# A change to a kernel

A Trainium2 kernel in Tile for eight cores. Each change is traced through the code before it is run; then its result is given, and at the end why.

## The inputs

From the reference program:

~~~python
D_MODEL = 2048
BATCH = 1
SEQ = 512
DEPTH = 1
N_META = 16
CHUNK = 64
BLOCK = 128
PAD = BLOCK - N_META
CONV_W = 4
EPS = 1e-6
NEG = -1e30
DN_HEADS = 6
DN_DK = 128
DN_DV = 128
GLA_HEADS = 5
GLA_DK = 64
GLA_DV = 128
GLA_RANK = 16
GLA_NORMALIZER = 16.0
FOX_HEADS = 5
FOX_D = 128
DN_W = DN_HEADS * DN_DV
DN_KW = DN_HEADS * DN_DK
GLA_KW = GLA_HEADS * GLA_DK
GLA_W = GLA_HEADS * GLA_DV
FOX_W = FOX_HEADS * FOX_D
MIX_W = DN_W + GLA_W + FOX_W
DN_CONV_CH = 2 * DN_KW + DN_W
COL_SIZES = (DN_KW, DN_KW, DN_W, DN_W, DN_HEADS, DN_HEADS,
             GLA_KW, GLA_KW, GLA_W, GLA_W, GLA_RANK,
             FOX_W, FOX_W, FOX_W, FOX_W, FOX_HEADS)
IN_COLS = sum(COL_SIZES)
kernel_name = 'hymba_style_deltanet_gla_fox_hybrid'
_drawn_inputs = setup_float32
def setup_float32(seed: int = 0) -> dict:
    key = jax.random.key(0)
    ks = jax.random.split(key, 16)
    f32 = jnp.float32
    x = jax.random.normal(ks[0], (BATCH, SEQ, D_MODEL), f32)
    meta_tokens = jax.random.normal(ks[1], (N_META, D_MODEL), f32)
    norm_w = 1.0 + 0.02 * jax.random.normal(ks[2], (DEPTH, D_MODEL), f32)
    w_in = jax.random.normal(ks[3], (DEPTH, D_MODEL, IN_COLS), f32) * D_MODEL ** -0.5
    conv_w = jax.random.normal(ks[4], (DEPTH, CONV_W, DN_CONV_CH), f32) * CONV_W ** -0.5
    a_log = jnp.log(jax.random.uniform(ks[5], (DEPTH, DN_HEADS), f32, 1.0, 16.0))
    dt = jnp.exp(jax.random.uniform(ks[6], (DEPTH, DN_HEADS), f32, math.log(1e-3), math.log(1e-1)))
    dt_bias = dt + jnp.log(-jnp.expm1(-dt))
    dn_norm_w = 1.0 + 0.02 * jax.random.normal(ks[7], (DEPTH, DN_DV), f32)
    w_gk2 = jax.random.normal(ks[8], (DEPTH, GLA_RANK, GLA_KW), f32) * GLA_RANK ** -0.5
    b_gk = 0.1 * jax.random.normal(ks[9], (DEPTH, GLA_KW), f32)
    gla_norm_w = 1.0 + 0.02 * jax.random.normal(ks[10], (DEPTH, GLA_DV), f32)
    b_f = 2.0 + 0.5 * jax.random.normal(ks[11], (DEPTH, FOX_HEADS), f32)
    w_out = jax.random.normal(ks[12], (DEPTH, MIX_W, D_MODEL), f32) * (MIX_W ** -0.5) * (2 * DEPTH) ** -0.5
    final_norm_w = 1.0 + 0.02 * jax.random.normal(ks[13], (D_MODEL,), f32)
    return {'x': x, 'meta_tokens': meta_tokens, 'norm_w': norm_w, 'w_in': w_in, 'conv_w': conv_w,
            'a_log': a_log, 'dt_bias': dt_bias, 'dn_norm_w': dn_norm_w, 'w_gk2': w_gk2,
            'b_gk': b_gk, 'gla_norm_w': gla_norm_w, 'b_f': b_f, 'w_out': w_out,
            'final_norm_w': final_norm_w}
def setup_float32(seed=0):
    import zlib
    import numpy as np
    out = dict(_drawn_inputs(seed))
    spreads = {}
    factors = {'norm_w': 4.449,
     'a_log': 4.117,
     'dn_norm_w': 8.0,
     'b_gk': 5.891,
     'gla_norm_w': 8.0,
     'b_f': 4.113,
     'final_norm_w': 2.774}
    for name, (base, spread) in spreads.items():
        noise = np.random.default_rng([zlib.crc32(name.encode()), seed]).standard_normal(out[name].shape)
        drawn = base * np.exp(spread * noise) if base else spread * noise
        out[name] = jnp.asarray(drawn.astype(out[name].dtype))
    for name, factor in factors.items():
        out[name] = (out[name] * factor).astype(out[name].dtype)
    return out
def setup_inputs():
    return {k: jnp.asarray(v).astype(jnp.bfloat16) for k, v in setup_float32(0).items()}
~~~

## The kernel

This version passes the check below. Parts that the changes do not touch are left out, as marked.

~~~python
import concourse.bass as bass
from concourse import mybir
from concourse.replica_groups import get_cc_xor_peer_info
BF = mybir.dt.bfloat16
F32 = mybir.dt.float32
A = mybir.AluOpType
AF = mybir.ActivationFunctionType
GROUPS = [list(range(8))]
NM = 16
T = 528
KT = 16
EPS = 1e-6
C_DQ, C_DK, C_DV, C_DZ, C_DB, C_DA = 0, 768, 1536, 2304, 3072, 3078
C_GQ, C_GK, C_GV, C_GZ, C_GL = 3084, 3404, 3724, 4364, 5004
C_FQ, C_FK, C_FV, C_FZ, C_FF = 5020, 5660, 6300, 6940, 7580
def input_shard_spec():
    return {"w_out": (None, None, ("core_a", "core_b", "hbm"))}
def bc(ap, shape):
    while len(ap.shape) < len(shape):
        ap = ap.unsqueeze(len(ap.shape))
    return ap.to_broadcast(shape)
def dsl(s, n):
    return slice(s, s + n) if isinstance(s, int) else bass.ds(s, n)
def mid_bc(ap, n):
    p, f = ap.shape
    return ap.unsqueeze(1).to_broadcast([p, n, f])
class K:
    def __init__(self, tc, ins, outs):
        self.tc, self.nc, self.ins, self.outs = tc, tc.nc, ins, outs
    def pt(self, tag, shape, dt=F32):
        return self.ps.tile(shape, dt, name=tag, bufs={"p": 2, "g": 2, "d": 3}[tag])
    def m0_init(self, pool):
        nc = self.nc
        self.m0t = self.ps.tile([128, 512], F32, name="m0")
        self.m0o = 0
        z = self.zeros
        for _ in range(4):
            nc.tensor.matmul(self.m0t[:], z[:, 0:128], z[:], start=True, stop=True)
    def m0(self, n, rows=128):
        o = self.m0o
        self.m0o += n
        assert self.m0o <= 512
        return self.m0t[0:rows, o:o + n]
    def mm0(self, out, lhsT, rhs):
        self.nc.tensor.matmul(out, lhsT, rhs, start=False, stop=True, skip_group_check=True)
    def constants(self, pool):
        nc = self.nc
        c = self.c = {}
        def sel(name, dtype, op, pattern_step=-1, base=0, ch=1):
            t = pool.tile([128, 128], dtype, name=name)
            nc.gpsimd.affine_select(
                t[:], c["one_f" if dtype == F32 else "one_b"][:], pattern=[[pattern_step, 128]],
                compare_op=op, fill=0.0, base=base, channel_multiplier=ch)
            c[name] = t
            return t
        for nm, dt in (("one_b", BF), ("one_f", F32)):
            c[nm] = pool.tile([128, 128], dt, name=nm)
            nc.gpsimd.memset(c[nm][:], 1.0)
            sel("id_b" if dt == BF else "id_f", dt, A.is_equal)
        c["eps"] = pool.tile([128, 1], F32, name="eps")
        nc.gpsimd.memset(c["eps"][:], EPS)
        self.pool_loads()
        sg = c["seg16"] = pool.tile([128, NM], F32, name="seg16")
# ... lines 64 to 70 left out
        bd = pool.tile([128, 128], BF, name="bd")
# ... lines 72 to 74 left out
        c["sld_b"] = pool.tile([128, 128], BF, name="sld_b")
        c["slo_b"] = pool.tile([128, 128], BF, name="slo_b")
        nc.gpsimd.tensor_tensor(c["sld_b"][:], c["sl_b"][:], bd[:], A.mult)
        nc.gpsimd.tensor_tensor(c["slo_b"][:], c["sl_b"][:], c["sld_b"][:], A.subtract)
    def static_loads(self, top):
        nc, ins = self.nc, self.ins
        xf = top.tile([128, 4, 2304], BF, name="xfin")
        self.xnat = xf[:, :, 0:2048]
        self.fin = [xf[:, t, :].rearrange("p (r c) -> p r c", r=8) for t in range(4)]
        raw = self.raw = top.tile([74, 128], BF, name="praw")
        rawn = self.rawn = top.tile([16, 128], BF, name="prawn")
        self.mt = top.tile([NM, 2048], BF, name="mt")
        self.mtf = top.tile([128, 256], BF, name="mtf")
        g = self.gp = top.tile([128, 17], BF, name="gp")
        self.w2all = top.tile([17, 320], BF, name="w2all")
# ... lines 90 to 97 left out
    def pool_loads(self):
        nc, ins, g = self.nc, self.ins, self.gp
        for o, n, nm in ((0, 6, "dt_bias"), (6, 6, "a_log"), (12, 5, "b_f")):
            nc.gpsimd.dma_start(out=g[:, o:o + n], in_=ins[nm][0].partition_broadcast(128))
        nc.gpsimd.dma_start(out=self.w2all[0:16, :], in_=ins["w_gk2"][0])
        nc.gpsimd.dma_start(out=self.w2all[16:17, :], in_=ins["b_gk"][:, :])
    def norm_cols(self, pool):
        nc = self.nc
        ps = self.pt("d", [128, 16], BF)
        nc.tensor.transpose(ps[:], self.rawn[:], self.c["id_b"][0:16, 0:16])
        self.nwc = pool.tile([128, 16], F32, name="nwc")
        nc.vector.tensor_copy(self.nwc[:], ps[:])
    def conv_cols(self, pool):
        nc = self.nc
        ps = self.pt("d", [128, 74], BF)
        nc.tensor.transpose(ps[:], self.raw[:], self.c["id_b"][0:74, 0:74])
        self.pc = pool.tile([128, 74], F32, name="pcols")
        nc.vector.tensor_copy(self.pc[:], ps[:])
        self.hw = self.pc[:, 72:74]
    def param_late(self, pool):
        self.gpf = pool.tile([128, 17], F32, name="gpf")
        self.nc.vector.tensor_copy(self.gpf[:], self.gp[:])
    def x_dma(self, c):
        x = self.ins["x"][0].rearrange("(t p) d -> p t d", p=128)
        self.nc.sync.dma_start(out=self.xnat[:, :, 512 * c:512 * c + 512], in_=x[:, :, 512 * c:512 * c + 512])
    def begin(self, pool):
        self.spool = pool
        self.hT = pool.tile([128, KT, T], BF, name="hT")
        self.rb = pool.tile([128, T], F32, name="rb")
        self.rcol = pool.tile([128, 5], F32, name="rcol")
        self.ssq = pool.tile([128, 4, 2], F32, name="ssq")
        self.mss = pool.tile([128, 1], F32, name="mss")
        self.nc.vector.memset(self.rcol[:, 4:5], 0.0)
        self.sqj = [pool.tile([128, 1024], BF, name=f"sqj{i}") for i in range(2)]
        self.m0_init(pool)
        self.norm_cols(pool)
    def meta_h(self):
        nc, c = self.nc, self.c
        pmt = self.pt("d", [128, KT, NM], BF)
        for k in range(KT):
            nc.tensor.transpose(pmt[:, k, :], self.mt[:, 128 * k:128 * k + 128], c["id_b"][0:NM, 0:NM])
        nc.vector.tensor_tensor(self.hT[:, :, 0:NM], pmt[:], bc(self.nwc[:, 0:KT], [128, KT, NM]), A.mult)
    def meta_sumsq(self):
        nc = self.nc
        nc.vector.scalar_tensor_tensor(self.sqj[0][:, 0:256], self.mtf[:], 1.0, self.mtf[:], A.mult, A.mult, accum_out=self.mss[:])
        h2 = self.xnat[:, 3, 1024:2048]
        nc.vector.scalar_tensor_tensor(self.sqj[0][:], h2, 1.0, h2, A.mult, A.mult, accum_out=self.ssq[:, 3, 1:2])
    def x_block(self, k):
        nc = self.nc
        ps = self.pt("d", [128, 4, 128], BF)
        for t in range(4):
            nc.tensor.transpose(ps[:, t, :], self.xnat[:, t, 128 * k:128 * k + 128], self.c["id_b"][:])
        psv = ps[:].rearrange("p a b -> p (a b)")
        nc.vector.tensor_scalar(self.hT[:, k, NM:T], psv, self.nwc[:, k:k + 1], None, A.mult)
    def x_sumsq(self, h):
        nc = self.nc
        sl = slice(1024 * h, 1024 * h + 1024)
        for t in range(4 - h):
            nc.scalar.activation(self.sqj[1][:], self.xnat[:, t, sl], AF.Square, accum_out=self.ssq[:, t, h:h + 1])
# ... lines 157 to 174 left out
    def wtile(self, pool, name, cols):
        t = pool.tile([128, KT, sum(n for _, n in cols)], BF, name=name)
        return t, cols
    def wpart(self, wt, eng, k0=0, k1=KT):
        t, cols = wt
        w = self.ins["w_in"][0].rearrange("(k p) c -> p k c", p=128)
        o = 0
        for s, n in cols:
            src = w[:, k0:k1, s:s + n] if isinstance(s, int) else w[:, k0:k1, bass.ds(s, n)]
            eng.dma_start(out=t[:, k0:k1, o:o + n], in_=src)
            o += n
    def wload(self, pool, name, cols, eng):
        wt = self.wtile(pool, name, cols)
        self.wpart(wt, eng)
        return wt[0]
    def hidden(self, pool, wk, wsm, nsm, h=None, hB=None):
        wd = None
        with self.tc.manual_schedule(engines={mybir.EngineType.PE, mybir.EngineType.DVE, mybir.EngineType.Activation}):
# ... lines 193 to 202 left out
            self.sst = pool.tile([128, 5], F32, name="sstot")
# ... lines 204 to 207 left out
            if hB is not None:
                self.w2 = pool.tile([17, 128], BF, name="w2")
# ... lines 210 to 214 left out
    def proj_small_mm(self, wsm, nsm):
        m = self.m0(5 * nsm).rearrange("p (t c) -> p t c", t=5)
        for t in range(5):
            lo = NM + 128 * t if t < 4 else 0
            for k in range(KT):
                self.mm0(m[:, t, :], self.hT[:, k, lo:lo + 128], wsm[:, k, :])
        return m
    def proj_small(self, m, nsm):
        nc = self.nc
        sm = self.spool.tile([128, 5, nsm], F32, name="sm")
        nc.gpsimd.memset(sm[:, 4, :], 0.0)
        nc.vector.tensor_tensor(sm[:, 0:4, :], m[:, 0:4, :], bc(self.rcol[:, 0:4], [128, 4, nsm]), A.mult)
        nc.vector.tensor_scalar(sm[0:NM, 4, :], m[0:NM, 4, :], self.rcol[0:NM, 4:5], None, A.mult)
        return sm
    def proj_T(self, w, meta=True):
        nc = self.nc
        ps = self.pt("p", [128, 512])
        pm = self.m0(NM) if meta else None
        for k in range(KT):
            nc.tensor.matmul(ps[:], w[:, k, :], self.hT[:, k, NM:T], start=k == 0, stop=k == KT - 1)
            if meta:
                self.mm0(pm, w[:, k, :], self.hT[:, k, 0:NM])
        return ps, pm
    def proj_tok(self, w, off, dst):
        nc = self.nc
        pm = self.m0(NM)
        for k in range(KT):
            self.mm0(pm, w[:, k, off:off + 128], self.hT[:, k, 0:NM])
        vm = self.spool.tile([128, NM], BF, name="vmT", bufs=2)
        nc.vector.tensor_tensor(vm[:], pm, self.rb[:, 0:NM], A.mult)
        pv = self.pt("g", [NM, 128], BF)
        nc.tensor.transpose(pv[:], vm[:], self.c["id_b"][:])
        nc.scalar.copy(dst[0:NM, 4, :], pv[:])
        for h in range(2):
            ps = self.pt("p", [128, 2, 128])
            for i in range(2):
                lo = NM + 256 * h + 128 * i
                for k in range(KT):
                    nc.tensor.matmul(ps[:, i, :], self.hT[:, k, lo:lo + 128], w[:, k, off:off + 128],
                                     start=k == 0 and i == 0, stop=k == KT - 1, skip_group_check=True)
            nc.vector.tensor_tensor(dst[:, 2 * h:2 * h + 2, :], ps[:], bc(self.rcol[:, 2 * h:2 * h + 2], [128, 2, 128]), A.mult)
    def evict_T(self, dst_m, dst_x, pr):
        nc = self.nc
        ps, pm = pr
        nc.vector.tensor_tensor(dst_x, ps[:], self.rb[:, NM:T], A.mult)
        if dst_m is not None:
            nc.vector.tensor_tensor(dst_m, pm, self.rb[:, 0:NM], A.mult)
    def sigmoid(self, pool, z, n):
        nc = self.nc
        e = pool.tile([128, n], F32, name="silu_e", bufs=2)
        nc.scalar.activation(e[:], z, AF.Exp, scale=-1.0)
        nc.scalar.activation(e[:], e[:], AF.Ln, bias=1.0)
        sg = pool.tile([128, n], BF, name="silu_s", bufs=2)
        nc.scalar.activation(sg[:], e[:], AF.Exp, scale=-1.0)
        return sg
    def zgate(self, pool, w, name):
        nc = self.nc
        pr = self.proj_T(w, meta=False)
        z = pool.tile([128, 512], BF, name="zraw", bufs=2)
        self.evict_T(None, z[:], pr)
        nc.vector.tensor_scalar(z[:], z[:], -40.0, None, A.max)
        sg = self.sigmoid(pool, z[:], 512)
        s = pool.tile([128, 512], BF, name=name)
        nc.vector.tensor_tensor(s[:], z[:], sg[:], A.mult)
        return s
    def zgate_parts(self, pool, w, on, og):
        nc = self.nc
        for h, (o, n) in enumerate(((0, 256), (256, 128), (384, 128))):
            cs = slice(o, o + n)
            xs = slice(NM + o, NM + o + n)
            ps = self.pt("p", [128, n])
            for k in range(KT):
                nc.tensor.matmul(ps[:], w[:, k, :], self.hT[:, k, xs], start=k == 0, stop=k == KT - 1)
            z = pool.tile([128, n], BF, name=f"zh{h}")
            nc.vector.tensor_tensor(z[:], ps[:], self.rb[:, xs], A.mult)
            nc.vector.tensor_scalar(z[:], z[:], -40.0, None, A.max)
            sg = self.sigmoid(pool, z[:], n)
            nc.vector.tensor_tensor(z[:], z[:], on[:, cs], A.mult)
            nc.vector.tensor_tensor(og[:, cs], z[:], sg[:], A.mult)
    def zpart(self, pool, w, pid):
        nc = self.nc
        sl = dsl(pid * 64 + NM, 64)
        ps = self.pt("g", [128, 64])
        for k in range(KT):
            nc.tensor.matmul(ps[:], w[:, k, :], self.hT[:, k, sl], start=k == 0, stop=k == KT - 1)
        z = pool.tile([128, 64], BF, name="zpr")
        nc.vector.tensor_tensor(z[:], ps[:], self.rb[:, sl], A.mult)
        nc.vector.tensor_scalar(z[:], z[:], -40.0, None, A.max)
        sg = self.sigmoid(pool, z[:], 64)
        nc.gpsimd.tensor_tensor(self.zs[:], z[:], sg[:], A.mult)
    def softplus(self, pool, out, u, shape, tag):
        nc = self.nc
        t = pool.tile(shape, F32, name=tag)
        nc.vector.scalar_tensor_tensor(t[:], u, -1.0, u, A.mult, A.min)
        nc.scalar.activation(t[:], t[:], AF.Exp)
        nc.scalar.activation(t[:], t[:], AF.Ln, bias=1.0)
        nc.vector.scalar_tensor_tensor(out, u, 0.0, t[:], A.max, A.add)
    def out_norm(self, pool, po, wcol, tag, name):
        nc, c = self.nc, self.c
        o2 = pool.tile([128, 512], BF, name="o2")
        nc.scalar.activation(o2[:], po, AF.Square)
        ss = self.pt(tag, [128, 512])
        nc.tensor.matmul(ss[:], c["one_b"][:], o2[:], start=True, stop=True)
        rs = pool.tile([128, 512], F32, name="ors")
        nc.scalar.activation(rs[:], ss[:], AF.Ln, scale=1.0 / 128, bias=c["eps"][:])
        rsb = pool.tile([128, 512], BF, name="orsb")
        nc.scalar.activation(rsb[:], rs[:], AF.Exp, scale=-0.5)
        tt = pool.tile([128, 512], BF, name="on" + name)
        nc.vector.scalar_tensor_tensor(tt[:], po, wcol, rsb[:], A.mult, A.mult)
        return tt
    def dn_pre(self, pool, pr):
        nc = self.nc
        pre = pool.tile([128, 3 + T], BF, name="dnpre", bufs=2)
        nc.vector.memset(pre[:, 0:3], 0.0)
        self.evict_T(pre[:, 3:3 + NM], pre[:, 3 + NM:3 + T], pr)
        return pre
    def dn_conv(self, pool, pre, wd, name, meta=True):
# ... lines 332 to 335 left out
        y = pool.tile([128, T], BF, name="dny", bufs=2)
# ... lines 337 to 344 left out
        dst = pool.tile([128, T], BF, name=name)
        nc.vector.tensor_tensor(dst[:, lo:T], y[:, lo:T], sg[:], A.mult)
        return dst
    def dn_gates(self, pool, sm, h, dt_c, alog_c):
        nc, c = self.nc, self.c
        ea = pool.tile([128, 1], F32, name="ea")
        nc.scalar.activation(ea[:], alog_c, AF.Exp)
        nc.vector.tensor_scalar(ea[:], ea[:], -1.0, None, A.mult)
        u = pool.tile([128, 5, 2], F32, name="dgu")
        nc.vector.tensor_scalar(u[:, :, 0:1], sm[:, :, dsl(h, 1)], -1.0, None, A.mult)
        nc.vector.tensor_scalar(u[:, :, 1:2], sm[:, :, dsl(h + 6, 1)], dt_c, None, A.add)
        sp = pool.tile([128, 5, 2], F32, name="dgsp")
        self.softplus(pool, sp[:], u[:], [128, 5, 2], "dgt")
        beta = pool.tile([128, 5], F32, name="dgbeta")
        nc.scalar.activation(beta[:], sp[:, :, 0], AF.Exp, scale=-1.0)
        la = pool.tile([128, 5], F32, name="dgla")
        nc.vector.tensor_scalar(la[:], sp[:, :, 1], ea[:], None, A.mult)
        m16 = pool.tile([128, 1], F32, name="dgm16")
# ... lines 363 to 368 left out
        eg = pool.tile([128, 3, 5], F32, name="dgeg")
        nc.scalar.activation(eg[:], pc, AF.Exp)
        sl = pool.tile([128, 5, 128], F32, name="dgsl")
# ... lines 372 to 378 left out
        E = pool.tile([128, 4, 128], BF, name="dgE")
        nc.scalar.activation(E[:], pd[:], AF.Exp)
        Em = pool.tile([NM, NM], BF, name="dgEm")
        nc.scalar.activation(Em[:], pdm, AF.Exp)
        Ei = pool.tile([128, 4, 128], BF, name="dgEi")
        Ed = pool.tile([128, 4, 128], BF, name="dgEd")
        Eo = pool.tile([128, 4, 128], BF, name="dgEo")
# ... lines 386 to 390 left out
    def dn_inverse(self, pool, kT):
        nc, c, g = self.nc, self.c, self.dg
        X = slice(NM, T)
        idb = c["id_b"]
        PT = lambda dt=F32, n=128: self.pt("d", [128, 4, n], dt)
        k2 = pool.tile([128, T], BF, name="dk2")
# ... lines 397 to 401 left out
        rk = pool.tile([128, 5], F32, name="drk")
        nc.scalar.activation(rk[:], pn, AF.Ln, bias=c["eps"][:])
        nc.scalar.activation(rk[:], rk[:], AF.Exp, scale=-0.5)
        c1 = pool.tile([128, 5], F32, name="dc1")
        c2 = pool.tile([128, 5], F32, name="dc2")
        cw = pool.tile([128, 5], F32, name="dcw")
        nc.vector.tensor_tensor(c1[:], g["beta"][:], rk[:], A.mult)
        nc.vector.tensor_tensor(c2[:], c1[:], rk[:], A.mult)
        def ch(t):
            return slice(NM + 128 * t, NM + 128 * t + 128)
# ... lines 412 to 414 left out
        Ld = pool.tile([128, 4, 128], BF, name="dLd")
        Lo = pool.tile([128, 4, 128], BF, name="dLo")
# ... lines 417 to 422 left out
        Lm = pool.tile([NM, NM], BF, name="dLm")
        nc.vector.scalar_tensor_tensor(Lm[:], pkm, c2[0:NM, 4:5], g["Em"][:], A.mult, A.mult)
        def transp(src, name, eng=0, dst=None):
            p = PT(BF)
            for t in range(4):
                nc.tensor.transpose(p[:, t, :], src[:, t, :], idb[:])
            d = pool.tile([128, 4, 128], BF, name=name)
            (nc.vector.tensor_copy if eng == 0 else nc.scalar.copy)(d[:], p[:])
            return d
        def mm4(l, r, ident=False):
            p = PT()
            for t in range(4):
                nc.tensor.matmul(p[:, t, :], l[:, t, :], r[:, t, :], start=True, stop=not ident)
                if ident:
                    nc.tensor.matmul(p[:, t, :], idb[:], r[:, t, :], start=False, stop=True)
            return p
        def ev(p, name, eng):
            d = pool.tile([128, 4, 128], BF, name=name)
            (nc.vector.tensor_copy if eng == 0 else nc.scalar.copy)(d[:], p[:])
            return d
        def addev(p, n, name):
            d = pool.tile([128, 4, 128], BF, name=name)
            nc.vector.tensor_tensor(d[:], p[:], n[:], A.add)
            return d
        Ud = transp(Ld, "dUd", 1)
        Uo = transp(Lo, "dUo", 1)
        N = pool.tile([128, 4, 128], BF, name="dN0")
        nc.vector.tensor_tensor(N[:], mid_bc(idb[:], 4), Ud[:], A.subtract)
        P, Q = Ud, Ld
        for s in range(4):
# ... lines 453 to 456 left out
            Q = ev(pq, f"dQ{s}", 1)
            if not last:
                P = ev(pp, f"dP{s}", 1)
            N = addev(mm4(Q, N), N, f"dN{s + 1}")
        NT = transp(N, "dNT", 1)
        Z = ev(mm4(NT, Uo), "dZ", 1)
        ZT = ev(mm4(Uo, NT), "dZT", 0)
# ... lines 464 to 466 left out
        N6 = pool.tile([128, 4, 128], BF, name="dN6")
        nc.vector.tensor_tensor(N6[:], N5[:], pn_[:], A.subtract)
        def mmm(l, r):
            p = self.pt("g", [NM, NM])[:]
            nc.tensor.matmul(p, l, r, start=True, stop=True)
            return p
        def evm(p, name):
            d = pool.tile([NM, NM], BF, name=name)
            nc.scalar.copy(d[:], p)
            return d
        Um = evm(mmm(Lm[:], idb[0:NM, 0:NM]), "dUm")
        Nm = pool.tile([NM, NM], BF, name="dNm0")
        nc.vector.tensor_tensor(Nm[:], idb[0:NM, 0:NM], Um[:], A.subtract)
        P, Q = Um, Lm
        for s in range(3):
# ... lines 482 to 486 left out
            if not last:
                P = evm(pp, f"dPm{s}")
            Q = Q2
            pn_ = mmm(Q[:], Nm[:])
            N2 = pool.tile([NM, NM], BF, name=f"dNm{s + 1}")
# ... lines 492 to 494 left out
    def dn_out(self, pool, qT, kT, vT, inv):
        nc, c, g = self.nc, self.c, self.dg
        X = slice(NM, T)
        idb = c["id_b"]
        N6, Nm, rk, c1, c2, cw = inv
        PT = lambda dt=F32, n=128: self.pt("d", [128, 4, n], dt)
        def ch(t):
            return slice(NM + 128 * t, NM + 128 * t + 128)
        def transp(src, name, eng=0):
            p = PT(BF)
            for t in range(4):
                nc.tensor.transpose(p[:, t, :], src[:, t, :], idb[:])
            d = pool.tile([128, 4, 128], BF, name=name)
            (nc.vector.tensor_copy if eng == 0 else nc.scalar.copy)(d[:], p[:])
            return d
        q2 = pool.tile([128, 512], BF, name="dq2")
# ... lines 511 to 514 left out
        rq = pool.tile([128, 4], F32, name="drq")
# ... lines 516 to 518 left out
        rqe = pool.tile([128, 4], F32, name="drqe")
        nc.vector.scalar_tensor_tensor(cw[:], c2[:], -1.0, g["eg"][:, 0, :], A.mult, A.mult)
        nc.vector.tensor_tensor(rqe[:], rq[:], g["eg"][:, 0, 0:4], A.mult)
        dq = pool.tile([128, 4, 128], BF, name="ddq")
# ... lines 523 to 531 left out
        R = pool.tile([128, 4, 256], BF, name="dR")
        Kd = pool.tile([128, 4, 128], BF, name="dKd")
        Qt = pool.tile([128, 4, 128], BF, name="dQt")
# ... lines 535 to 545 left out
        Vm = pool.tile([NM, 128], BF, name="dVm")
        Km = pool.tile([NM, 128], BF, name="dKm")
# ... lines 548 to 552 left out
        QK = pool.tile([128, 4, 128], BF, name="dQK")
        for t in range(4):
            nc.vector.scalar_tensor_tensor(QK[:, t, :], pqk[:, t, :], rq[:, t:t + 1], g["Ei"][:, t, :], A.mult, A.mult)
        QKT = transp(QK, "dQKT", 1)
        UW = pool.tile([128, 4, 256], BF, name="dUW")
# ... lines 558 to 565 left out
        Umv = pool.tile([NM, 128], BF, name="dUmv")
# ... lines 567 to 570 left out
        FT = pool.tile([128, 3, 128], BF, name="dFT")
        nc.scalar.copy(FT[:], pf[:, 0:3, :])
        Sb = pool.tile([128, 4, 128], BF, name="dSb")
        Sf = pool.tile([128, 4, 128], F32, name="dSf")
# ... lines 575 to 590 left out
        QE = pool.tile([128, 4, 128], BF, name="dQE")
# ... lines 592 to 597 left out
    def gla_gates(self, pool, glT):
# ... lines 599 to 605 left out
        e = pool.tile([128, 256 + NM], F32, name="gle")
        ls = pool.tile([128, 256 + NM], F32, name="gls")
# ... lines 608 to 613 left out
        G = pool.tile([128, 256 + NM], F32, name="glG")
# ... lines 615 to 617 left out
        dk = pool.tile([128, 2, 320], F32, name="gdk")
# ... lines 619 to 624 left out
        dq = pool.tile([128, 8, 32], F32, name="gdq")
        nc.vector.tensor_tensor(dq[:], G8, G8[:, :, 15:16].to_broadcast([128, 8, 32]), A.subtract)
        dl = pool.tile([128, 2, 2], F32, name="gdl")
        nc.vector.tensor_copy(dl[:, :, 0:1], G2[:, :, 127:128])
        nc.vector.tensor_tensor(dl[:, :, 1:2], G2[:, :, 127:128], G2[:, :, 111:112], A.subtract)
        dm = pool.tile([128, NM], F32, name="gdm")
        nc.vector.tensor_scalar(dm[:], G[:, 256:256 + NM], -1.0, G[:, 255 + NM:256 + NM], A.mult, A.add)
        ln8 = pool.tile([128, 1], F32, name="gln8")
        nc.gpsimd.memset(ln8[:], -2.0794415416798357)
        ek = pool.tile([128, 2, 320], BF, name="gek")
        eq = pool.tile([128, 2, 256], BF, name="geq")
        gl = pool.tile([128, 2, 2], F32, name="ggl")
        em = pool.tile([128, NM], BF, name="gem")
# ... lines 638 to 643 left out
    def gla_ops(self, pool, pr, gates):
# ... lines 645 to 648 left out
        q = pool.tile([128, 256], BF, name="gq")
        k = pool.tile([128, 256], BF, name="gk")
        km = pool.tile([64, NM], BF, name="gkm")
# ... lines 652 to 657 left out
        Kt = pool.tile([128, 2, 4, 128], BF, name="gKt")
        Qx = pool.tile([128, 4, 128], BF, name="gQx")
        Qs = pool.tile([128, 256], BF, name="gQs")
# ... lines 661 to 673 left out
    def gla(self, pool, ops, gl, vt):
# ... lines 675 to 677 left out
        aT = pool.tile([128, 4, 128], BF, name="gaT")
# ... lines 679 to 683 left out
        pkd = self.pt("g", [128, 2, 128], BF)
        for i in range(2):
            nc.tensor.transpose(pkd[:, i, :], Kt[:, i, 3, :], c["id_b"][:])
        Kd = pool.tile([128, 2, 128], BF, name="gKd")
        nc.scalar.copy(Kd[:], pkd[:])
        pkm = self.pt("g", [NM, 64], BF)
        nc.tensor.transpose(pkm[:], km[:], c["id_b"][0:64, 0:64])
        Km = pool.tile([NM, 64], BF, name="gKm")
        nc.scalar.copy(Km[:], pkm[:])
        Sb = pool.tile([128, 4, 128], BF, name="gSb")
        nc.gpsimd.memset(Sb[:], 0.0)
        def states():
            pSa = self.pt("g", [128, 3, 128], F32)
            nc.tensor.matmul(pSa[0:64, 2, :], Km[:], vt[0:NM, 4, :], start=True, stop=True)
            for t in range(2):
                nc.tensor.matmul(pSa[:, t, :], Kd[:, t % 2, :], vt[:, t, :], start=True, stop=True)
            pSb = self.pt("g", [128, 128], F32)
            nc.tensor.matmul(pSb[:], Kd[:, 0, :], vt[:, 2, :], start=True, stop=True)
            pS = (pSa[:, 0, :], pSa[:, 1, :], pSb[:])
            Gs = pool.tile([128, 4, 128], F32, name="gGs")
            Sf = pool.tile([128, 3, 128], F32, name="gSf")
            nc.vector.tensor_copy(Sb[0:64, 0, :], pSa[0:64, 2, :])
            nc.vector.tensor_copy(Sf[0:64, 0, :], pSa[0:64, 2, :])
            for t in range(3):
                p, po_ = ph(t), ph(t + 1)
                nc.scalar.activation(Gs[p, t, :], pS[t][p, :], AF.Copy, scale=gl[p, t % 2, 1:2])
                if t < 2:
                    nc.vector.scalar_tensor_tensor(Sf[po_, t + 1, :], Sf[p, t, :], gl[p, t % 2, 0:1], Gs[p, t, :], A.mult, A.add)
                nc.vector.scalar_tensor_tensor(Sb[po_, t + 1, :], Sf[p, t, :], gl[p, t % 2, 0:1], Gs[p, t, :], A.mult, A.add)
            def fin():
                po = self.pt("g", [128, 4, 128], F32)
                for t in range(4):
                    nc.tensor.matmul(po[:, t, :], vt[:, t, :], aT[:, t, :], start=True, stop=False)
                    nc.tensor.matmul(po[:, t, :], Sb[:, t, :], Qs[:, 128 * (t % 2):128 * (t % 2) + 128], start=False, stop=True)
                return po[:].rearrange("p a b -> p (a b)")
            return fin
        return states
    def gla_glT(self, pool, gl):
        nc = self.nc
        glT = pool.tile([17, T], BF, name="glT")
        nc.gpsimd.memset(glT[:], 1.0)
        smb = pool.tile([128, 5, 16], BF, name="smb")
        nc.vector.tensor_copy(smb[:], gl)
        pgl = self.pt("g", [16, 4, 128], BF)
        for t in range(4):
            nc.tensor.transpose(pgl[:, t, :], smb[:, t, :], self.c["id_b"][:])
        pgm = self.pt("g", [16, NM], BF)
        nc.tensor.transpose(pgm[:], smb[0:NM, 4, :], self.c["id_b"][0:NM, 0:NM])
        nc.vector.tensor_copy(glT[0:16, NM:T], pgl[:].rearrange("p a b -> p (a b)"))
        nc.vector.tensor_copy(glT[0:16, 0:NM], pgm[:])
        return glT
    def fox_decay(self, pool, ffc, name):
        nc, c = self.nc, self.c
        u = pool.tile([128, 5], F32, name="fu")
        nc.vector.tensor_scalar(u[:], ffc, -1.0, None, A.mult)
        lf = pool.tile([128, 5], F32, name="flf")
        self.softplus(pool, lf[:], u[:], [128, 5], "fut")
        m16 = pool.tile([128, 1], F32, name="fm16")
        nc.gpsimd.affine_select(m16[:], c["one_f"][:, 0:1], pattern=[[0, 1]], compare_op=A.is_ge,
                                fill=0.0, base=NM - 1, channel_multiplier=-1)
        nc.vector.tensor_tensor(lf[:, 4:5], lf[:, 4:5], m16[:], A.mult)
        pt = self.pt("g", [128, 5])[:]
        nc.tensor.matmul(pt, c["one_f"][:], lf[:], start=True, stop=True)
        tot = pool.tile([128, 5], F32, name="ftot")
        nc.vector.tensor_copy(tot[:], pt)
        off = pool.tile([128, 4], F32, name="foff")
        nc.vector.tensor_copy(off[:, 0:1], tot[:, 4:5])
        for t in range(3):
            nc.vector.tensor_tensor(off[:, t + 1:t + 2], off[:, t:t + 1], tot[:, t:t + 1], A.add)
        tl = pool.tile([128, 5, 128], F32, name="ftl")
        for t in range(5):
            nc.gpsimd.tensor_scalar(tl[:, t, :], c["triu_f"][:], lf[:, t:t + 1], None, A.mult)
        Cb = pool.tile([128, T], F32, name="fCb" + name)
        pcb = self.pt("g", [128, 4, 128], F32)
        for t in range(4):
            nc.tensor.matmul(pcb[:, t, :], c["one_f"][:], tl[:, t, :], start=True, stop=True)
        for t in range(4):
            nc.vector.tensor_scalar(Cb[:, NM + 128 * t:NM + 128 * t + 128], pcb[:, t, :], off[:, t:t + 1], None, A.add)
        pcm = self.pt("g", [128, NM])[:]
        nc.tensor.matmul(pcm, c["one_f"][:], tl[:, 4, 0:NM], start=True, stop=True)
        nc.vector.tensor_copy(Cb[:, 0:NM], pcm)
        return Cb
    def fox(self, pool, qT, kT, vt, Cb, name, tag="d"):
        nc, c = self.nc, self.c
        pl = []
        place = ((0, 0), (2, 0), (0, 128), (1, 0))
        order = (0, 2, 3, 1)
        p1, p2 = [None] * 4, [None] * 4
        for t in order:
            nx = 128 * (t + 1)
            b, o = place[t]
            if b == len(pl):
                pl.append(self.pt(tag, [128, 512]))
            p = pl[b][:, o:o + nx]
            qs = qT[:, 128 * t:128 * t + 128]
            nc.tensor.matmul(p, qs, kT[:, NM:NM + nx], start=o == 0, stop=False, skip_group_check=True)
            nc.tensor.matmul(p[:, nx - 128:nx], c["id_b"][:], c["neg"][:], start=False, stop=True, skip_group_check=True)
            m = self.m0(NM)
            self.mm0(m, qs, kT[:, 0:NM])
            p1[t], p2[t] = p, m
        Ls, mxs = [None] * 4, [None] * 4
        for t in order:
            nx = 128 * (t + 1)
            L = pool.tile([128, NM + nx], F32, name=f"fL{t}")
            nc.vector.tensor_tensor(L[:, 0:NM], p2[t], Cb[:, 0:NM], A.add)
            nc.vector.tensor_tensor(L[:, NM:NM + nx], p1[t], Cb[:, NM:NM + nx], A.add)
            mx = pool.tile([128, 1], F32, name=f"fmx{t}")
            nc.vector.reduce_max(mx[:], L[:], axis=mybir.AxisListType.X)
            nc.vector.tensor_scalar(mx[:], mx[:], -1.0, None, A.mult)
            Ls[t], mxs[t] = L, mx
        def fin(on=None):
            Ps, dgs = [None] * 4, [None] * 4
            for t in order:
                nx = 128 * (t + 1)
                Pb = pool.tile([128, NM + nx], BF, name=f"fP{t}")
                sm = pool.tile([128, 1], F32, name=f"fsm{t}")
                nc.scalar.activation(Pb[:], Ls[t][:], AF.Exp, bias=mxs[t][:], accum_out=sm[:])
                nc.vector.reciprocal(sm[:], sm[:])
                dg = pool.tile([128, 128], BF, name=f"fdg{t}")
                nc.vector.tensor_scalar(dg[:], c["id_b"][:], sm[:], None, A.mult)
                Ps[t], dgs[t] = Pb, dg
            pTm = self.pt("g", [NM, 4, 128], F32)
            for t in range(4):
                nc.tensor.matmul(pTm[:, t, :], Ps[t][:, 0:NM], dgs[t][:], start=True, stop=True)
            PTm = pool.tile([NM, 4, 128], BF, name="fPTm")
            PTs = []
            for t in range(4):
                pT = self.pt("d", [128, 4, 128], F32)
                for j in range(t + 1):
                    nc.tensor.matmul(pT[:, j, :], Ps[t][:, NM + 128 * j:NM + 128 * j + 128], dgs[t][:], start=True, stop=True)
                PT = pool.tile([128, t + 1, 128], BF, name=f"fPT{t}")
                (nc.scalar.copy if t % 2 else nc.vector.tensor_copy)(PT[:], pT[:, 0:t + 1, :])
                PTs.append(PT)
            nc.vector.tensor_copy(PTm[:], pTm[:])
            po = self.pt("g", [128, 4, 128], F32)
            for t in range(4):
                nc.tensor.matmul(po[:, t, :], vt[0:NM, 4, :], PTm[:, t, :], start=True, stop=False)
                for j in range(t + 1):
                    nc.tensor.matmul(po[:, t, :], vt[:, j, :], PTs[t][:, j, :], start=False, stop=j == t)
            on = on or pool.tile([128, 512], BF, name="on" + name)
            nc.scalar.copy(on[:], po[:].rearrange("p a b -> p (a b)"))
            return on
        return fin
    def arm(self, slotA, slotB, pid):
        with self.tc.sbuf_pool(name="arm", bufs=1) as pool, self.tc.psum_pool(name="psum", bufs=1) as ps:
            self.ps = ps
            (self.arm_dn if slotA[0] == "dn" else self.arm_fox)(pool, slotA[1], slotB[0], slotB[1], pid)
            self.tail_loads(self.pid)
    def conv_diag(self, pool, h, part, name, eng):
        wd = pool.tile([128, 4, 128], BF, name=name)
        for i in range(4):
            eng.tensor_scalar(wd[:, i, :], self.c["id_b"][:], self.pc[:, dsl(h + (18 * i + 6 * part), 1)], None, A.mult)
        return wd
    def arm_dn(self, pool, hA, kB, hB, pid):
        nc, ins = self.nc, self.ins
        gla = kB == "gla"
        w_eng = nc.sync
        wk = self.wtile(pool, "w_k", [(hA * 128 + C_DK, 128)])
        self.wpart(wk, w_eng, 0, 8)
        self.wpart(wk, w_eng, 8, 16)
        gcols = [(C_GL, 16)] if gla else [(C_FF, 5)]
        nsm = 12 + gcols[0][1]
        wsm = self.wload(pool, "w_sm", [(C_DB, 12)] + gcols, w_eng)
        wv = self.wload(pool, "w_v", [(hA * 128 + C_DV, 128)], w_eng)
        wq = self.wload(pool, "w_q", [(hA * 128 + C_DQ, 128)], w_eng)
        if gla:
            wB = [self.wload(pool, "w_qk", [(hB * 64 + C_GQ, 64), (hB * 64 + C_GK, 64)], w_eng)]
        else:
            wB = [self.wload(pool, "w_" + n + "B", [(hB * 128 + o, 128)], w_eng) for n, o in (("k", C_FK), ("q", C_FQ))]
        wvB = self.wload(pool, "w_vB", [(hB * 128 + (C_GV if gla else C_FV), 128)], w_eng)
        wzA = self.wload(pool, "w_zA", [(hA * 128 + C_DZ, 128)], w_eng)
        wzB = self.wload(pool, "w_zB", [(hB * 128 + C_GZ, 128)], w_eng) if gla else None
        kpr, wd, m = self.hidden(pool, wk[0], wsm, nsm, hA, hB if gla else None)
        self.wpart((wk[0], [(C_FZ, 128)]), w_eng)
        kpre = self.dn_pre(pool, kpr)
        kT = self.dn_conv(pool, kpre, wd[0], "dkT")
        sm = self.proj_small(m, nsm)
        if not gla:
            self.const_fox(pool)
        dt_c, al_c = self.gpf[:, dsl(hA, 1)], self.gpf[:, dsl(hA + 6, 1)]
        self.dn_gates(pool, sm[:, :, 0:12], hA, dt_c, al_c)
        if gla:
            gates = self.gla_gates(pool, self.gla_glT(pool, sm[:, :, 12:28]))
        else:
            ff = pool.tile([128, 5], F32, name="ffB")
            nc.vector.tensor_scalar(ff[:], sm[:, :, 12 + hB], self.gpf[:, 12 + hB:13 + hB], None, A.add)
            Cb = self.fox_decay(pool, ff[:], "B")
        vpre = self.dn_pre(pool, self.proj_T(wv))
        qpre = self.dn_pre(pool, self.proj_T(wq))
        with self.tc.high_priority(offset=120):
            inv = self.dn_inverse(pool, kT)
        vT = self.dn_conv(pool, vpre, wd[1], "dvT")
        qT = self.dn_conv(pool, qpre, wd[2], "dqT", meta=False)
        po = self.dn_out(pool, qT, kT, vT, inv)
        onA = self.out_norm(pool, po, self.hw[:, 0:1], "d", "A")
        vt = pool.tile([128, 5, 128], BF, name="vtB")
        if gla:
            ops = self.gla_ops(pool, self.proj_T(wB[0]), gates)
            states = self.gla(pool, ops, gates[2], vt)
            zA = self.zgate(pool, wzA, "szA")
            nc.gpsimd.tensor_tensor(self.og[0][:], onA[:], zA[:], A.mult)
            self.zpart(pool, wk[0], pid)
            self.proj_tok(wvB, 0, vt)
            onB = self.out_norm(pool, states()(), self.hw[:, 1:2], "g", "B")
            self.zgate_parts(pool, wzB, onB, self.og[1])
        else:
            k, q = self.fox_kq(pool, [self.proj_T(w) for w in wB], "B")
            fin = self.fox(pool, q, k, vt, Cb, "B", "g")
            zA = self.zgate(pool, wzA, "szA")
            nc.gpsimd.tensor_tensor(self.og[0][:], onA[:], zA[:], A.mult)
            self.zpart(pool, wk[0], pid)
            self.proj_tok(wvB, 0, vt)
            fin(self.og[1])
    def arm_fox(self, pool, hA, kB, hB, pid):
        nc, ins = self.nc, self.ins
        w_eng = nc.sync
        wkA = self.wtile(pool, "w_kA", [(hA * 128 + C_FK, 128)])
        self.wpart(wkA, w_eng, 0, 8)
        self.wpart(wkA, w_eng, 8, 16)
        wsm = self.wload(pool, "w_sm", [(C_FF, 5)], w_eng)
        wqA = self.wload(pool, "w_qA", [(hA * 128 + C_FQ, 128)], w_eng)
        wv = self.wload(pool, "w_v", [(hA * 128 + C_FV, 256)], w_eng)
        wkB = self.wload(pool, "w_kB", [(hB * 128 + C_FK, 128)], w_eng)
        wqB = self.wload(pool, "w_qB", [(hB * 128 + C_FQ, 128)], w_eng)
        wz = self.wload(pool, "w_z", [(hA * 128 + C_FZ, 256)], w_eng)
        self.const_fox(pool)
        kpr, _, m = self.hidden(pool, wkA[0], wsm, 5)
        self.wpart((wkA[0], [(C_FZ, 128)]), w_eng)
        sm = self.proj_small(m, 5)
        kA, qA = self.fox_kq(pool, [kpr, self.proj_T(wqA)], "A")
        vt = [pool.tile([128, 5, 128], BF, name=f"vt{i}") for i in range(2)]
        ffs = []
        for i, h in enumerate((hA, hB)):
            f = pool.tile([128, 5], F32, name=f"ff{i}")
            nc.vector.tensor_scalar(f[:], sm[:, :, dsl(h, 1)].rearrange("p t c -> p (t c)"), self.gpf[:, dsl(h + 12, 1)], None, A.add)
            ffs.append(f)
        Cbs = [self.fox_decay(pool, f[:], n) for f, n in zip(ffs, "AB")]
        self.proj_tok(wv, 0, vt[0])
        onA = self.fox(pool, qA, kA, vt[0], Cbs[0], "A")()
        kBt, qBt = self.fox_kq(pool, [self.proj_T(wkB), self.proj_T(wqB)], "B")
        self.proj_tok(wv, 128, vt[1])
        onB = self.fox(pool, qBt, kBt, vt[1], Cbs[1], "B")()
        zA = self.zgate(pool, wz[:, :, 0:128], "szA")
        nc.gpsimd.tensor_tensor(self.og[0][:], onA[:], zA[:], A.mult)
        self.zpart(pool, wkA[0], pid)
        zB = self.zgate(pool, wz[:, :, 128:256], "szB")
        nc.vector.tensor_tensor(self.og[1][:], onB[:], zB[:], A.mult)
    def const_fox(self, pool):
        nc = self.nc
        neg = self.c["neg"] = pool.tile([128, 128], BF, name="neg")
        nc.gpsimd.memset(neg[:], 0.0)
        nc.gpsimd.affine_select(neg[:], neg[:], pattern=[[-1, 128]], compare_op=A.is_ge,
                                fill=-1e30, base=0, channel_multiplier=1)
    def fox_kq(self, pool, prs, sfx):
        nc = self.nc
        kT = pool.tile([128, T], BF, name="fkT" + sfx)
        qT = pool.tile([128, 512], BF, name="fqT" + sfx)
        self.evict_T(kT[:, 0:NM], kT[:, NM:T], prs[0])
        nc.vector.scalar_tensor_tensor(qT[:], prs[1][0][:], 128.0 ** -0.5, self.rb[:, NM:T], A.mult, A.mult)
        return kT, qT
    def tail_loads(self, pid):
        nc, ins = self.nc, self.ins
        wo, xres, fwb = self.wo, self.xres, self.fwb
        w = ins["w_out"][0]
        rb = lambda r0, n: w[r0:r0 + 128 * n, :].rearrange("(r p) c -> p r c", p=128)
        wov = wo[:].rearrange("p (r a) c -> p r a c", a=2)
        e = nc.sync
        e.dma_start(out=wov[:, 0:6, 0, :], in_=rb(0, 6))
        e.dma_start(out=wov[:, 0:5, 1, :], in_=rb(768, 5))
        e.dma_start(out=wov[:, 5, 1, :], in_=w[1408:1536, :])
        e.dma_start(out=wov[:, 6:8, :, :].rearrange("p r a c -> p (r a) c"), in_=rb(1536, 4))
        e.dma_start(out=xres[:], in_=ins["x"][0].rearrange("(t p) c -> p t c", p=128)[:, :, bass.ds(pid * 256, 256)])
        e.dma_start(out=fwb[:], in_=ins["final_norm_w"][bass.ds(pid * 256, 256)].partition_broadcast(128))
    def within(self, v, lo, hi):
        return self.nc.s_assert_within(v, lo, hi, skip_runtime_bounds_check_because="the arm's tc.If on the core index implies it")
    def run(self):
        nc, tc, ins, outs = self.nc, self.tc, self.ins, self.outs
        pid = self.pid = nc.partition_id()
        nc.scalar.preload_act_table_set("natural_log_exp_and_others")
        with tc.sbuf_pool(name="top", bufs=1) as top:
            self.og = [top.tile([128, 512], BF, name=f"og{a}") for a in range(2)]
            every = [top.tile([128, 8, 512], BF, name=f"every{a}") for a in range(2)]
            self.zs = top.tile([128, 64], BF, name="zs")
            ez = self.ez = top.tile([128, 8, 64], BF, name="ez")
            self.wo = top.tile([128, 16, 256], BF, name="wo")
            self.xres = top.tile([128, 4, 256], BF, name="xres")
            self.fwb = top.tile([128, 256], BF, name="fwb")
            self.zeros = top.tile([128, 512], BF, name="zeros")
            nc.vector.memset(self.zeros[:], 0.0)
            self.static_loads(top)
            with tc.manual_schedule(engines={mybir.EngineType.Pool}):
                self.constants(top)
            with tc.If(pid == 5) as c1:
                self.arm(("dn", 5), ("fox", 0), 5)
            with c1.Else():
                with tc.If(pid < 5) as c2:
                    h = self.within(pid, 0, 4)
                    self.arm(("dn", h), ("gla", h), pid)
                with c2.Else():
                    f0 = self.within(pid * 2 - 11, 1, 3)
                    self.arm(("fox", f0), ("fox", f0 + 1), pid)
            with tc.sbuf_pool(name="tail", bufs=1) as tp:
                fin = self.fin
                for t in range(4):
                    nc.vector.memset(fin[t], 0.0)
                with tc.collective(replica_groups=GROUPS, shared_outs=[ez[:]] + [e[:] for e in every], sems=3) as cc:
                    zi = cc.remote_dma_broadcast_einops(ez[:], self.zs[:], remote_sem=cc.sems[2], repeat="R p f -> S p R f")
                    incs = [cc.remote_dma_broadcast_einops(every[a][:], self.og[a][:], remote_sem=cc.sems[a], repeat="R p f -> S p R f")
                            for a in range(2)]
                    cc.wait_inc(cc.sems[2], zi, acquire=[ez[:]])
                    for a in range(2):
                        cc.wait_inc(cc.sems[a], incs[a], acquire=[every[a][:]])
                self.tail(tp, every, fin)
    def tail(self, tp, every, fin):
        nc, tc, outs = self.nc, self.tc, self.outs
        wo, xres, fwb = self.wo, self.xres, self.fwb
        ys = [tp.tile([128, 258], BF, name=f"y{t}") for t in range(4)]
        with tc.psum_pool(name="pso", bufs=1) as ps:
            pst = [ps.tile([128, 256], F32, name=f"po{t}") for t in range(4)]
            g5 = tp.tile([128, 512], BF, name="g5")
            nc.vector.tensor_tensor(g5[:], every[1][:, 5, :], self.ez[:].rearrange("p r f -> p (r f)"), A.mult)
            for a in range(2):
                for t in range(4):
                    for r in (0, 1, 2, 3, 4, 6, 7, 5):
                        e = g5 if a and r == 5 else every[a][:, r, :]
                        nc.tensor.matmul(pst[t][:], e[:, 128 * t:128 * t + 128], wo[:, 2 * r + a, :],
                                         start=a == 0 and r == 0, stop=a == 1 and r == 5)
            for t in range(4):
                y = ys[t]
                yf = tp.tile([128, 256], F32, name="yf", bufs=2)
                nc.vector.tensor_tensor(yf[:], pst[t][:], xres[:, t, :], A.add)
                sq = tp.tile([128, 256], BF, name="ysq", bufs=2)
                ssq = tp.tile([128, 1], F32, name="yssq", bufs=2)
                nc.scalar.activation(sq[:], yf[:], AF.Square, accum_out=ssq[:])
                nc.vector.tensor_tensor(y[:, 0:256], yf[:], fwb[:], A.mult)
                nc.vector.tensor_copy(y[:, 256:257], ssq[:])
                nc.vector.tensor_tensor(y[:, 257:258], ssq[:], y[:, 256:257], A.subtract)
        with tc.collective(replica_groups=GROUPS, shared_outs=fin, sems=4) as cc:
            for arm in tc.SwitchCoreId([mybir.EngineType.Pool]):
                r = arm.logical % 8
                peer = lambda core, x: get_cc_xor_peer_info(core, x, node_id_4=arm.node_id_4)
                if r == 0:
                    cc.wait_entry_barrier(synchronizes=[])
                    n = sum(bin(peer(arm.logical + q, q).peer_dma_mask).count("1") for q in range(1, 8))
                    for t in range(4):
                        cc.wait_inc(cc.sems[t], n, acquire=[fin[t]])
                else:
                    pi = peer(arm.logical, r)
                    for t in range(4):
                        cc.remote_dma(fin[t][:, r, 0:258], ys[t][:], remote_sem=cc.sems[t], pid=pi.peer_pid,
                                      routing_id=pi.peer_routing_id, dma_engine_mask=pi.peer_dma_mask)
        with tc.manual_schedule(engines={mybir.EngineType.DVE, mybir.EngineType.Activation}):
            o = [tp.tile([128, 8, 256], BF, name=f"fo{t}") for t in range(4)]
            ss = [tp.tile([128, 2], F32, name=f"fss{t}") for t in range(4)]
            def stats(t):
                nc.vector.tensor_copy(fin[t][:, 0, 0:258], ys[t][:])
                nc.vector.reduce_sum(ss[t][:, 0:1], fin[t][:, :, 256:258], axis=mybir.AxisListType.XY)
                nc.scalar.activation(ss[t][:, 0:1], ss[t][:, 0:1], AF.Ln, scale=1.0 / 2048, bias=self.c["eps"][:])
                nc.scalar.activation(ss[t][:, 1:2], ss[t][:, 0:1], AF.Exp, scale=-0.5)
            def scale(t):
                nc.vector.tensor_scalar(o[t][:, 0:5, :], fin[t][:, 0:5, 0:256], ss[t][:, 1:2], None, A.mult)
                nc.scalar.activation(o[t][:, 5:8, :], fin[t][:, 5:8, 0:256], AF.Copy, scale=ss[t][:, 1:2])
                nc.sync.dma_start(out=outs[0][0, 128 * t:128 * t + 128, :].rearrange("p (a b) -> p a b", a=8), in_=o[t][:])
            stats(0)
            scale(0)
            stats(1)
            for t in range(1, 4):
                if t < 3:
                    stats(t + 1)
                scale(t)
def kernel(tc, ins, outs):
    K(tc, ins, outs).run()
~~~

## The check

Each version is built for the chip and then run in the instruction-level simulator with its race detector on. The run must end, and the outputs must be finite and agree with the reference within bounds. A version can fail by a data race, a semaphore race, a deadlock, NaN or inf, wrong values, a read of memory that it has not written, or a refusal by the build. The simulator fills memory that was never written with NaN and refuses most reads of bytes that still belong to an earlier tile. Tile gives a tile its slot at its first write; tiles of one tag take their slots in the order in which the code first writes them, while other ready work may be reordered; a deadlock over slots is found when the kernel is built.

## Change 1, to the kernel above

~~~diff
--- before.py
+++ after.py
@@ -884,7 +884,9 @@
             nc.gpsimd.tensor_tensor(self.og[0][:], onA[:], zA[:], A.mult)
             self.zpart(pool, wk[0], pid)
             self.proj_tok(wvB, 0, vt)
-            onB = self.out_norm(pool, states()(), self.hw[:, 1:2], "g", "B")
+            with self.tc.high_priority(offset=100):
+                out = states()()
+            onB = self.out_norm(pool, out, self.hw[:, 1:2], "g", "B")
             self.zgate_parts(pool, wzB, onB, self.og[1])
         else:
             k, q = self.fox_kq(pool, [self.proj_T(w) for w in wB], "B")
@@ -985,7 +987,7 @@
             with tc.sbuf_pool(name="tail", bufs=1) as tp:
                 fin = self.fin
                 for t in range(4):
-                    nc.vector.memset(fin[t], 0.0)
+                    nc.vector.memset(fin[t][:, :, 258:288], 0.0)
                 with tc.collective(replica_groups=GROUPS, shared_outs=[ez[:]] + [e[:] for e in every], sems=3) as cc:
                     zi = cc.remote_dma_broadcast_einops(ez[:], self.zs[:], remote_sem=cc.sems[2], repeat="R p f -> S p R f")
                     incs = [cc.remote_dma_broadcast_einops(every[a][:], self.og[a][:], remote_sem=cc.sems[a], repeat="R p f -> S p R f")
~~~

### Trace

1. Hunks in order.
   - `arm_dn`, gla branch: `out = states()()` now runs inside `high_priority(offset=100)`, and `out_norm` takes `out`. It touches PSUM tag "g" (2 slots: `pSa`, `pSb`, `po`) and the SBUF tiles `gGs`, `gSf`, `gSb`. No new tile, shape or index.
   - `run`: the memset of `fin[t]` shrinks from the whole [128, 8, 288] to columns 258:288 of each of the eight blocks. It touches `xfin`, bf16, 4 × 2304 per partition.

2. Hunk 1, data. Does `states` read `vt` before it is written? `self.proj_tok(wvB, 0, vt)` precedes it in the code and writes `dst[0:NM, 4, :]` and `dst[:, 2 * h:2 * h + 2, :]` for h = 0, 1. All five blocks read by `vt[0:NM, 4, :]` and `vt[:, t, :]` are covered, and Tile orders reads after writes whatever the priority.

3. Hunk 1, slots. Tag "g" is first written in code order: `zpart`'s `ps`, `proj_tok`'s `pv`, then `pSa`, `pSb`, `po`, then `out_norm`'s `ss`. `po` needs one free slot, that of `pSa` or of `pSb`; `pSa`'s readers are the copies into `Sb` and `Sf` and the activations for t = 0 and 1. None of those waits for `po`. `ss` needs the other of the two slots; `pSb`'s reader, the activation into `Gs[p, 2, :]`, precedes `fin`. `po` stays live beside `ss`, which makes two. No cycle; the offset changes only which ready work goes first. (`aT`'s and `Qs`'s writers are partly left out, but they come earlier in code.)

4. Hunk 2, layout. `self.fin` is `xf[:, t, :]` seen as 8 blocks of 288, so block r begins at flat column 288r. `xnat` is `xf[:, :, 0:2048]`, and `x_dma` writes only 512c to 512c+512, up to 2048. Block 0 is 0:288, block 3 is 864:1152, block 7 is 2016:2304. Within block 7, columns 0:32 hold x and 32:288 lie past 2048. The new memset covers flat 2274:2304 there, so 2048:2274 loses its only printed writer before the second collective. Lines of `static_loads` are left out; the printed views give `xf` no other use than `xnat` and `fin`.

5. The new memset operand is a bf16 SBUF view [128, 8, 30] with partition step one row, which is legal on VectorE. It still waits for x readers on the bytes it overlaps.

6. Who fills the blocks later? In the collective, `r = arm.logical % 8`. For r = 1 to 7 the core executes `cc.remote_dma(fin[t][:, r, 0:258], ys[t][:], ...)` to the XOR peer of r, which is core 0. For r = 0 the core only waits, with `n` summed over q = 1..7. Core 0 therefore gets blocks 1 to 7, columns 0:258, for every t, and `stats` copies its own `ys[t]` into block 0. All its reads, 0:256 and 256:258, are covered. On core 0 nothing is lost.

7. What about cores 1 to 7? They receive nothing, yet the code after the collective stands outside the switch. Each runs `stats(0)`: block 0 is written locally, then `reduce_sum(ss[t][:, 0:1], fin[t][:, :, 256:258], ...)` reads all eight blocks. Block 1 gives flat 544:546, block 3 gives 1120:1122, block 6 gives 1984:1986: old x values. Block 7 gives 2272:2274, beyond x and just before the memset's 2274. On these cores no printed line writes it. The full memset supplied zeros, which kept the sum finite and let Ln take it plus eps.

8. Consequence: unwritten bytes are NaN in the simulator, so the sum is NaN, and so are Ln, Exp and `ss[t][:, 1:2]`. `scale(t)` multiplies all eight blocks by it and stores through `nc.sync.dma_start(out=outs[0]...)`. The activation on `fin[t][:, 5:8, 0:256]` also reads block 7 columns 32:256 directly, likewise unwritten. The same happens for t = 1, 2, 3. Even without block 7, signed x values would be added to the sums.

9. Could remote writes race with x reads on core 0 now that the memset is narrow? `shared_outs=fin` and the entry barrier name the whole views, as with `every` and `ez`, which have no memset at all. The Trainium skill does not say how the collective orders them; no fault follows from a printed line.

10. Weighing: hunk 1 closes. Hunk 2 leaves seven cores reading never-written columns on every schedule. The bytes are accepted as NaN rather than belonging to an older tile, so the forecast is that a non-finite value appears in the statistics first; reporting it as an unwritten read is the near alternative.

Verdict before the run: it produces NaN or inf (chance of passing: 8 in 100).

### Result

The version read memory that it had not written, or went out of bounds.

~~~text
concourse.bass_interp.WorkerFailure: Worker process crashed during simulation: 2 (exit code 1), 3 (exit code 1), 5 (exit code 1), 8 (exit code 1)
Worker 2 raised RuntimeError: Attempt to read data for sbuf tensor xfin_116 (id: 16) accessed memory that's partially uninitialized
(The other workers' errors are in this exception's `raised`, and on stderr.)
~~~

## Why change 1 failed

Another version passed the same check. Against the failing version:

~~~diff
--- before.py
+++ after.py
@@ -987,7 +987,7 @@
             with tc.sbuf_pool(name="tail", bufs=1) as tp:
                 fin = self.fin
                 for t in range(4):
-                    nc.vector.memset(fin[t][:, :, 258:288], 0.0)
+                    nc.vector.memset(fin[t], 0.0)
                 with tc.collective(replica_groups=GROUPS, shared_outs=[ez[:]] + [e[:] for e in every], sems=3) as cc:
                     zi = cc.remote_dma_broadcast_einops(ez[:], self.zs[:], remote_sem=cc.sems[2], repeat="R p f -> S p R f")
                     incs = [cc.remote_dma_broadcast_einops(every[a][:], self.og[a][:], remote_sem=cc.sems[a], repeat="R p f -> S p R f")
~~~

The message names `xfin` and "partially uninitialized" memory, but no instruction. The read is likely `reduce_sum` over `fin[t][:, :, 256:258]` in `stats(0)`.

Block r of `fin[t]` starts at flat column 288r, so block 7 starts at 2016 and its columns 256:258 are 2272:2274. The printed x loads end at 2048. The narrowed memset `fin[t][:, :, 258:288]` starts in block 7 at 2274. So 2048:2274 has no printed local writer (part of `static_loads` is left out).

On core 0, `remote_dma` fills columns 0:258 of blocks 1 to 7 and `tensor_copy` fills block 0. The other seven cores only send, yet they run `stats` too. There `tensor_copy` writes block 0 alone, and the sum over eight blocks reaches 2272:2274.

The rule comes from the message: the simulator refuses a read such as this one of bytes never written. Restoring `nc.vector.memset(fin[t], 0.0)` cures it, because all 288 columns of every block are defined.

On a chip this is likely checker only (not run). Core 0 receives every byte it reads, and in the passing version the other cores already hold zeros in blocks 1 to 7, so their results are evidently not the ones compared.

The trace in hindsight. The forecast missed the kind of failure but reached its cause: step 7 found the read of 2272:2274 on seven cores.

Step 8, "so the sum is NaN", and step 10, "accepted as NaN", are false: the simulator does fill such memory with NaN, but the read itself was refused, so no sum was formed.

Step 9, "the entry barrier name the whole views": the wait in the code, `cc.wait_entry_barrier(synchronizes=[])`, has an empty list; `shared_outs=fin` names the views.

Steps 3 and 4 touch left-out lines of `gla`, `gla_ops` and `static_loads`. Step 9's doubt about remote writes against x reads on core 0 stays open. Step 8's second possibility, signed x in the sums, was not tested by this run; the passing version zeroes those bytes.

To carry over. When a memset over a receive buffer is narrowed, list which bytes each core still writes, including the cores that only send but run the same reading code afterwards. In the simulator, a read of bytes never written may be refused before any NaN appears.
